# A change to a kernel

A Trainium2 kernel in raw Bass. Each change is traced through the code before it is run; then its result is given, and at the end why.

## The inputs

From the reference program:

~~~python
D_MODEL = 1024
BATCH = 1
SEQ = 512
DEPTH = 2
HEAD_DIM = 64
RET_HEADS = 8
DIL_HEADS = 8
SB_HEADS = D_MODEL // HEAD_DIM
RET_WIDTH = RET_HEADS * HEAD_DIM
DIL_WIDTH = DIL_HEADS * HEAD_DIM
SB_WIDTH = SB_HEADS * HEAD_DIM
HYB_IN = 4 * RET_WIDTH + 3 * DIL_WIDTH
D_FF = 2816
BLOCK = 128
RET_CHUNK = 128
RET_ROPE_THETA = 10000.0
ROPE_THETA = 500000.0
ROPE_DIM = HEAD_DIM // 4
DILATED_PATTERNS = ((128, 1), (512, 4), (2048, 16))
NORM_EPS = 1e-6
GN_EPS = 1e-5
N_EVEN = (DEPTH + 1) // 2
N_ODD = DEPTH // 2
MIX_WIDTH = D_MODEL
POOL_WIDTH = D_MODEL // 2
POOL_WINDOWS = (2, 4, 8, 16)
POOL_GROUPS = len(POOL_WINDOWS)
POOL_GC = POOL_WIDTH // POOL_GROUPS
NSA_HEADS = (MIX_WIDTH - POOL_WIDTH) // HEAD_DIM
KV_GROUPS = 2
HEADS_PER_GROUP = NSA_HEADS // KV_GROUPS
N_BRANCH = 3
CMP_LEN = 32
CMP_STRIDE = 16
SEL_LEN = 64
SEL_TOPN = 16
WINDOW = 512
Q_BLOCK = 128
D_FF_2 = 4 * D_MODEL
ROPE_THETA_2 = 10000.0
EPS = 1e-6
NEG = -1e30
FORCED_SCORE = 1e4
def setup_inputs(seed=0):
    out = dict(first_inputs(seed))
    for name, value in second_inputs(seed + 1).items():
        if name != "x":
            out[name + "_2"] = value
    return out
def setup_inputs(seed=0):
    import zlib
    import numpy as np
    out = dict(_drawn_inputs(seed))
    spreads = {}
    factors = {'ffn1_norm': 3.903,
     'ffn2_norm': 5.185,
     'ret_gn': 6.666,
     'final_norm': 2.67,
     'b_mod_2': 2.736,
     'norm1_2': 6.794,
     'q_norm_2': 8.0,
     'k_norm_2': 8.0}
    for name, (base, spread) in spreads.items():
        noise = np.random.default_rng([zlib.crc32(name.encode()), seed]).standard_normal(out[name].shape)
        drawn = base * np.exp(spread * noise) if base else spread * noise
        out[name] = __import__('jax').numpy.asarray(drawn.astype(out[name].dtype))
    for name, factor in factors.items():
        out[name] = (out[name] * factor).astype(out[name].dtype)
    return out
~~~

## The kernel

This version passes the check below. Parts that the changes do not touch are left out, as marked.

~~~python
from contextlib import ExitStack
import numpy as np
import concourse.bass as bass
from concourse import mybir
P = 128
SEQ = 512
D = 1024
KC = D // P
TB = SEQ // P
HD = 64
DEPTH = 2
D_FF = 2816
# ... lines 13 to 28 left out
PARAM_COLS = {}
# ... lines 30 to 41 left out
NORMS = ["ffn1_0", "mix_0", "ffn2_0", "ffn1_1", "mix_1", "ffn2_1", "final", "n1_0", "n2_0", "n1_1", "n2_1"]
N_PARAM = layout(PARAM_COLS, [
# ... lines 44 to 58 left out
        self.hnorms = 0
        self.order = range(KC)
        self.fresh = False
        self.pending_split = None
# ... lines 63 to 65 left out
        self.deferred = False
# ... lines 67 to 80 left out
        self.mid = None
        self.soon = None
        self.third = None
# ... lines 84 to 90 left out
        self.rewrite = False
# ... lines 92 to 112 left out
def hybrid_stack_kernel(nc, A, out, stop=None):
# ... lines 114 to 176 left out
        for half in range(2):
# ... lines 178 to 187 left out
    with ExitStack() as ctx:
# ... lines 189 to 198 left out
        xT = sb("xT", [P, KC, SEQ])
# ... lines 200 to 218 left out
        params = sb("params", [P, N_PARAM])
# ... lines 220 to 250 left out
        def C(name, lo=0, n=None):
            at, width = CONST_COLS[name]
            return consts[:, at + lo:at + (width if n is None else lo + n)]
        def PR(name, i, n=1):
            at, _ = PARAM_COLS[name]
# ... lines 256 to 262 stand in the diff
            "hn_done", "dv_half", "dv_first", "ff_scaled", "bias_col", "dec_loaded", "ret_s", "ret_p", "ret_o", "ret_copy", "ret_mean", "ret_cen", "ret_gate",
            "ret_y", "att_s", "att_max", "att_exp", "att_t", "att_pt", "att_o", "att_rec", "att_r", "att_rc", "att_w",
            "att_y", "sb_z", "sb_abs", "sb_e", "sb_ln", "sb_sp", "sb_msk", "sb_high", "sb_low", "sb_sum",
            "sb_cut", "sb_a", "sb_exp", "sb_o", "sb_y", "pl_sum", "pl_tail", "pl_x", "pl_mm", "gate_t",
# ... lines 267 to 269 left out
            "v_bd",
        ]:
# ... lines 272 to 278 stand in the diff
            if not isinstance(i, int) or i >= 2:
                sp.wait_ge(s["w_lo_done"], i - 1)
            for dst, src in fill(raw[:, e % 2]):
                sp.dma_start(dst, src).then_inc(w_loaded[e % 2], 16)
        def split_hi(eng, i, e):
            eng.wait_ge(w_loaded[e % 2], i * 16 + (32 - 16 * (e % 2)))
            if not isinstance(i, int) or i >= 2:
                eng.wait_ge(s["slab_used"], i - 1)
            eng.copy(w_hi[:, e % 2], raw[:, e % 2]).then_inc(s["w_hi_done"], 1)
        def split_lo(eng, i, e):
            eng.wait_ge(s["w_hi_done"], i + 1)
            eng.tensor_tensor(w_lo[:, e % 2], raw[:, e % 2], w_hi[:, e % 2].bitcast(F32),
                              ALU.subtract).then_inc(s["w_lo_done"], 1)
        def part_hi(eng, i, part, parts):
            if part == 0:
                eng.wait_ge(w_loaded[i % 2], i * 16 + (32 - 16 * (i % 2)))
                eng.wait_ge(s["slab_used"], i - 1)
            cols = slice(part * SLAB // parts, (part + 1) * SLAB // parts)
            ins = eng.copy(w_hi[:, i % 2, cols], raw[:, i % 2, cols])
            if part == parts - 1:
                ins.then_inc(s["w_hi_done"], 1)
        def part_lo(eng, i, part, parts):
            if part == 0:
                eng.wait_ge(s["w_hi_done"], i + 1)
            cols = slice(part * SLAB // parts, (part + 1) * SLAB // parts)
            ins = eng.tensor_tensor(w_lo[:, i % 2, cols], raw[:, i % 2, cols], w_hi[:, i % 2, cols].bitcast(F32), ALU.subtract)
            if part == parts - 1:
                ins.then_inc(s["w_lo_done"], 1)
            return ins
# ... lines 308 to 322 left out
        def proj_piece_T(pe, e, bank, piece, inc, soon=None, soon_at=2):
            wbuf, hbuf = (w_hi, w_lo), (h_hi, h_lo)
            for k in range(KC):
                for n, (a, b) in enumerate(THREE):
                    at = k * 256 + piece * P
                    mm = pe.matmul(ps[:, bank], wbuf[a][:, e % 2, at:at + P], hbuf[b][:, k],
                                   start=(k == 0 and n == 0), stop=(k == KC - 1 and n == 2))
                if k == soon_at and soon:
                    soon()
            if inc:
                mm.then_inc(s["slab_used"], 1)
        def keep_warm(pe, bank, n=1):
            for _ in range(n):
                pe.matmul(ps[:, bank], h_hi[:, 7, 0:P], h_hi[:, 7], start=True, stop=True)
        def pe_sums(pe, c, j):
            pe.wait_ge(s["sq_done"], c.sq + (4, 4, 6, 8)[j])
            for o in range(2):
                mm = pe.matmul(ps[qk_rows(o), 1], PR("ones", 0, HD), act[:, 2 * j + o], start=(j == 0), stop=(j == 3),
                               skip_group_check=True)
            if j == 3:
                mm.then_inc(s["sums_done"], 1)
                c.sq += KC
        def pe_added_means(pe, c):
            c.added += 1
            pe.wait_ge(s["sq_added"], 3 * c.added)
            for b in range(TB):
                mm = pe.matmul(ps[:, 0, b:b + 1], act[:, 0, b * P:(b + 1) * P], PR("col_d", 3, 1),
                               start=(b == 0), stop=(b == TB - 1), skip_group_check=True)
            mm.then_inc(s["ssq_done"], 1)
            c.sq += KC
        def pe_two_means(pe, c, i):
            pe.wait_ge(s["sq_done"], c.sq + i + 1)
# ... lines 355 to 360 left out
        def pe_fold(pe, c, col, n):
            c.folds += 1
            pe.wait_ge(s["sums_copied"], c.folds)
            for b in range(TB):
                mm = pe.matmul(ps[:, 0, n * b:n * b + n], rstd[:, b * P:(b + 1) * P], PR("col_d", col, n),
                               start=(b == 0), stop=(b == TB - 1), skip_group_check=True)
            mm.then_inc(s["ssq_done"], 1)
        def pe_bcast(pe, c, of=rcol, bank=1, chain=6):
            c.chain += chain
            if c.norm == 1:
                pe.wait_ge(s["consts_loaded"], 16)
            pe.wait_ge(s["norm_chain"], c.chain)
            for b in range(TB):
                mm = pe.transpose(ps[:, bank, b * P:(b + 1) * P], of[:, b:b + 1].to_broadcast([P, P]), C("ident"))
            mm.then_inc(s["bcast_done"], 1)
        def pe_first_proj(pe, c):
            first = c.norm == 1
            if first:
                pe.wait_ge(s["first_lo"], 1)
            else:
                pe.wait_ge(s["w_lo_done"], c.slab + 1)
# ... lines 382 to 388 stand in the diff
                        mm = pe.matmul(ps[:, bank + piece], wbuf[a][:, c.slab % 2, at:at + P], hbuf[b][:, k],
                                       start=(i == 0 and n == 0), stop=(i == KC - 1 and n == 2))
                if i == KC - 1:
                    mm.then_inc(s["slab_used"], 1)
                elif not c.deferred and not c.rewrite:
                    mm.then_inc(s["u_used"], 1)
            for i, k in enumerate(c.order):
                if first and i == KC // 2:
                    pe.wait_ge(s["w_lo_done"], 1)
                chunk(i, k)
                if c.deferred:
                    pass
                elif c.kinds == 2:
# ... lines 402 to 404 left out
                    elif i == 5:
                        pe_bcast(pe, c, r_both, 1, 7)
                elif i == 1:
                    for j in range(4):
                        pe_sums(pe, c, j)
                elif i == 2:
# ... lines 411 to 426 stand in the diff
            c.slab += 1
            c.proj += 1
            if c.deferred:
                return 1
            c.hnorms += 1
            c.rewrite = True
# ... lines 433 to 435 left out
            for i, k in enumerate(c.order):
                chunk(i, k)
                if i == 2 and c.kinds == 2:
                    pe_bcast(pe, c, rcol, 3, 6)
            c.rewrite = False
# ... lines 441 to 445 left out
        def pe_proj(pe, c, n, kind):
# ... lines 447 to 457 left out
            s0, q0 = c.slab, c.proj
            def first_by_piece():
                bank = 4 + 2 * (q0 % 2)
                pe.wait_ge(s["w_lo_half"], c.rewrites)
                pe.wait_ge(s["scaled"], 2 * c.rewrites - 1)
                proj_piece_T(pe, s0, bank, 0, False, lambda: pe.wait_ge(s["w_lo_done"], s0 + 1), 3)
                pe.wait_ge(s["scaled"], 2 * c.rewrites)
                proj_piece_T(pe, s0, bank + 1, 1, True)
            def step(j, e):
                if c.by_piece:
                    c.by_piece = False
                    first_by_piece()
                    return
                pe.wait_ge(s["w_lo_done"], j + (s0 + 1))
                if not isinstance(j, int) or q0 + j >= 2:
                    pe.wait_ge(s["evac_act"], j + (q0 - 1))
                    pe.wait_ge(s["evac_dve"], j + (q0 - 1))
                bank = 4 + 2 * ((q0 + e) % 2)
                if kind == "G":
                    wbuf, hbuf = (w_hi, w_lo), (h_hi, h_lo)
                    for k in range(KC):
                        for m, (a, b) in enumerate(THREE):
                            mm = pe.matmul(ps[0:24, bank], wbuf[a][:, (s0 + e) % 2, k * 256:k * 256 + 24], hbuf[b][:, k],
                                           start=(k == 0 and m == 0), stop=(k == KC - 1 and m == 2))
                    mm.then_inc(s["slab_used"], 1)
                    return
                if kind == "T":
                    soon, c.soon = c.soon, None
                    proj_piece_T(pe, s0 + e, bank, 0, False, soon)
# ... lines 487 to 493 stand in the diff
                for t in range(TB):
                    o = ps[:, bank + t // 2, (t % 2) * 256:(t % 2) * 256 + width]
                    for k in range(KC):
                        for m, (a, b) in enumerate(THREE):
                            mm = pe.matmul(o, hbuf[b][:, k, t * P:(t + 1) * P],
                                           wbuf[a][:, (s0 + e) % 2, k * 256:k * 256 + width],
                                           start=(k == 0 and m == 0), stop=(k == KC - 1 and m == 2))
                    if t == 0 and c.mid:
                        c.mid()
                        c.mid = None
                    elif t == 1 and c.soon:
                        c.soon()
                        c.soon = None
                    elif t == 2 and c.third:
                        c.third()
                        c.third = None
                mm.then_inc(s["slab_used"], 1)
            lo = 0
            if q0 < 2:
                for j in range(2 - q0):
                    step(j, j)
                lo = 2 - q0
            elif (c.soon or begins_early) and n > 1:
                step(0, 0)
                lo = 1
# ... lines 519 to 523 left out
        def dense_T(pe, c, n):
            for _ in range(n):
# ... lines 526 to 528 left out
                bank = 4 + 2 * (c.proj % 2)
# ... lines 530 to 541 left out
        def pe_next_half(pe, c):
            wbuf, hbuf = (w_hi, w_lo), (h_hi, h_lo)
            for j, kind in enumerate("TTVVTT"):
                pe.wait_ge(s["w_lo_done"], c.slab + 1)
                e = c.slab % 2
                for part in range(2):
                    p = 2 * j + part
                    bank = 6 + p % 2
# ... lines 550 to 556 left out
                    for t in (0,) if kind == "T" else (2 * part, 2 * part + 1):
                        for k in range(KC):
                            for m, (a, b) in enumerate(THREE):
                                first, final = k == 0 and m == 0, k == KC - 1 and m == 2
# ... lines 561 to 568 left out
                                if ticks == 48:
                                    mm.then_inc(s["slab_used" if part else "nh_mm"], 1)
# ... lines 571 to 573 left out
        def advance(fill, n):
            for _ in range(n):
                next(fill, None)
# ... lines 577 to 633 left out
        def half_unit(spec, d):
            lo, per = spec["fill"]
# ... lines 636 to 644 left out
        def pe_outp_stick(pe, c, products):
# ... lines 646 to 658 left out
            for d in c.order:
                mm = products(0, 1, d, False, True)
                mm.then_inc(s["slab_used" if d == c.order[-1] else "bank_done"], 1)
# ... lines 662 to 664 left out
        def pe_outp(pe, c, n, after="act"):
            s0, r0 = c.slab, c.outp
# ... lines 667 to 674 left out
            def begin(j):
                pe.wait_ge(s["w_lo_done"], j + (s0 + 1))
# ... lines 677 to 705 left out
            def step(j, e):
                begin(j)
                for half in range(2):
                    for d in range(KC):
                        mm = products(e, half, d, False, False)
                mm.then_inc(s["slab_used"], 1)
            first_then_pairs(pe, 1, n - 1, step)
            begin(n - 1)
            for d in update_order(c):
                products(n - 1, 0, d, False, False)
                mm = products(n - 1, 1, d, False, True)
                mm.then_inc(s["slab_used" if d == update_order(c)[-1] else "bank_done"], 1)
# ... lines 718 to 722 left out
        def beside_proj(eng, c, n, last, step_work, split, a_split=None):
            s0, q0 = c.slab, c.proj
            def step(j, e, more, after=False):
                now = (lambda: split(eng, j + (s0 + 2), s0 + e)) if more else None
                step_work(j, e, 4 + 2 * ((q0 + e) % 2), None if after else now)
                if after and more:
                    now()
# ... lines 730 to 736 stand in the diff
                step(n - 1, n - 1, not last, True)
            c.slab += n
# ... lines 739 to 744 left out
        def a_split_hi(eng, c, j, e, ahead=0):
# ... lines 746 to 758 left out
        def a_split_lo(eng, c, j, e, ahead=0):
# ... lines 760 to 765 left out
        def beside_outp(eng, c, n, last, split, a_split, begun):
            s0 = c.slab
# ... lines 768 to 777 left out
            s0, s1 = c.slab, c.slab + n
            def step(j, e, more, ahead):
                eng.wait_ge(s["slab_used"], j + (s0 + 1))
                if ahead:
                    a_split(eng, c, j + 2, e)
                if more:
                    split(eng, j + (s0 + 2), s0 + e)
# ... lines 785 to 814 left out
        def dve_turn(eng, c, xs, cos, sin, tmp, moved=m_two):
# ... lines 816 to 853 left out
        def dve_hn_factor(eng, c, m, w, col, upto=None, eps=EPS):
            c.hnb += 1
            ms, y, u = (hn_s[0:m, a, 0:w] for a in range(3))
            eng.wait_ge(s["hn_sum"], c.hnb if upto is None else upto)
# ... lines 858 to 906 left out
        def pe_attention(pe, c, spec, beside=None, begun=False, ahead=None):
            n = 4 * len(spec["pairs"])
            lo, per = spec["fill"]
# ... lines 910 to 954 left out
        def act_exp(eng, c, spec, i, heads=range(2)):
# ... lines 956 to 964 left out
        def act_attention(eng, c, spec, hook, begun=False):
            n = 4 * len(spec["pairs"])
            parts = spec["parts"]
            for i in range(-1, n + 1):
# ... lines 969 to 989 left out
                part = i - half_unit(spec, 3)
# ... lines 991 to 1008 left out
        def dve_attention(eng, c, spec, hook, gain, begun=False):
            n = 4 * len(spec["pairs"])
            n_mm = c.oq // 4 * 3
            for i in range(n + 2):
# ... lines 1013 to 1046 left out
                part = i - half_unit(spec, 3) - spec["parts"] - 1
# ... lines 1048 to 1067 left out
        def link(eng, ins, also=None):
            name = "dve_chain" if eng is nc.vector or "Vector" in type(eng).__name__ else "act_chain"
            if also is not None:
# ... lines 1071 to 1075 left out
        def _(sp):
# ... lines 1077 to 1079 left out
            def load_x(part):
                ks = slice(X_PARTS[part], X_PARTS[part + 1])
                sp.dma_start(xT[:, ks], A["xT"][:, ks]).then_inc(x_loaded[part], 16)
            w0, off0 = phases[1][2][0][1:]
            for half, landed in enumerate((s["first_loaded"], w_loaded[0])):
                ks = slice(4 * half, 4 * half + 4)
                for a in range(2):
                    sp.dma_start(raw[:, 0].rearrange("p (k n) -> p k n", n=256)[:, ks, a * P:(a + 1) * P],
# ... lines 1088 to 1102 stand in the diff
            decays_asked = False
            for pi, ph in enumerate(phases):
                if ph[0] == "proj":
# ... lines 1106 to 1129 left out
                elif ph[0] in ("nsa", "dilated") or ph[:2] == ("stick", 1):
# ... lines 1131 to 1137 left out
                    if ph[0] == "nsa":
                        sp.wait_ge(s["x_final"], KC)
                        sp.wait_ge(s["scaled"], 2 * (ph[1] + 1))
                        sp.dma_start(pool_w, A["pool_w_2"][ph[1]].rearrange("g c d -> c g d")).then_inc(s["pool_loaded"], 16)
                        sp.wait_ge(s["rope_moved"], 64 * (8 + 3 * (ph[1] + 1)))
# ... lines 1143 to 1158 left out
                elif ph[0] == "rope" and not decays_asked:
                    decays_asked = True
                    sp.wait_ge(s["x_ready"], KC * sum(q[0] == "outp" for q in phases[:pi]))
                    sp.dma_start(scr[:, 0:8], A["decays"].rearrange("h p t -> p h t")).then_inc(s["dec_loaded"], 16)
                elif ph[0] == "nsa_pre" and ph[2] == 1:
                    l = ph[1]
                    before = phases[:pi]
                    sp.wait_ge(s["x_ready"], KC * sum(q[0] == "outp" for q in before))
                    for g in range(2):
                        rows_g = slice(g * HD, g * HD + HD)
                        sp.dma_start(scr[rows_g, 4:12].rearrange("p a t -> p (a t)").rearrange("p (b l o) -> p b l o", b=2, l=CMP_LEN),
                                     A["cmp_w1_2"][l].rearrange("b (l d) o -> d b l o", d=HD)).then_inc(s["cm_w"], 16)
                        sp.dma_start(w2[rows_g], A["cmp_w2_2"][l].rearrange("b d o -> d b o")).then_inc(s["cm_w"], 16)
            outs = sum(ph[0] == "outp" for ph in phases)
            for i, d in enumerate(last_order):
                sp.wait_ge(s["x_ready"], KC * (outs - 1) + i + 1)
                sp.dma_start(out[:, d], xT[:, d]).then_inc(s["stored"], 16)
            sp.wait_ge(s["stored"], 16 * KC)
# ... lines 1177 to 1206 left out
        def slab_rope(c, j):
            bank = 4 + 2 * ((c.proj - 1) % 2)
# ... lines 1209 to 1254 left out
        def nh_ended(step):
            first = 0 if step == 0 else nh_ticks(step - 1, True)
# ... lines 1257 to 1280 left out
        def beside_projection(eng, c, ph, last, split, mine, name, next_ph=None, only=None):
            for i in range(len(ph[2])) if only is None else [only]:
                eng.wait_ge(s["slab_used"], c.slab + 1)
                bank = 4 + 2 * (c.proj % 2)
# ... lines 1285 to 1293 left out
                if ph[0] == "projG":
                    if mine == 0:
                        eng.copy(gates_T, ps[0:24, bank]).then_inc(s[name], 1)
# ... lines 1297 to 1310 left out
                elif c.first_scaled:
                    l = c.rewrites - 1
                    eng.wait_ge(s["bias_col"], 16)
                    for piece in range(2):
                        dst, _ = evac_projection(ph, i, bank, piece)
# ... lines 1316 to 1341 left out
                if c.factor and mine == 0:
                    eng.wait_ge(s["bcast_done"], c.bcasts)
                    eng.copy(rstd[:, :], ps[:, 3]).then_inc(s["x_factor"], 1)
# ... lines 1345 to 1354 left out
            eng.wait_ge(s["evac_dve"], c.proj)
        @block.tensor
# ... lines 1357 to 1365 stand in the diff
                    c.hnorms += 1
                    c.deferred = is_deferred(ph)
                    c.fresh = True
                    c.kinds = 1 if ph[3] is None else 2
# ... lines 1370 to 1413 left out
                elif ph[0] == "group_norm":
# ... lines 1415 to 1425 left out
                    elif step == 2:
                        def mid():
# ... lines 1428 to 1431 left out
                        def soon():
                            pe_hn_sum(pe, c, [nbuf[:, 0], nbuf[:, 1]], 0)
                        def third():
# ... lines 1435 to 1459 left out
                elif ph[0] == "stick":
                    half = ph[1]
                    u0 = 16 * half
                    q_at, k_at, v_of, _ = sb_homes(half)
                    if half == 0:
                        pe.wait_ge(s["evac_act"], c.proj - 2)
                        pe.wait_ge(s["evac_dve"], c.proj - 2)
                        next_half = pe_next_half(pe, c)
# ... lines 1468 to 1510 left out
                    def sb_o(v):
                        u = u0 + v
                        pair, J = sb_unit(u)
                        pe.wait_ge(s["sb_cut"], 2 * (u + 1))
# ... lines 1515 to 1526 left out
                    for v in range(17):
                        if half and v == 0:
                            advance(next_half, 24)
                        if v + ahead < 16:
                            sb_z(v + ahead)
                        if v < 16:
                            if half == 0:
# ... lines 1534 to 1541 stand in the diff
                                advance(out_half, 6)
                            sb_a(v)
# ... lines 1544 to 1550 stand in the diff
                                advance(out_half, 6)
                        if v:
                            sb_o(v - 1)
# ... lines 1554 to 1596 left out
                elif ph[0] == "nsa_pre":
# ... lines 1598 to 1608 left out
                    if step == 1:
                        pe.wait_ge(s["x_factor"], 1)
# ... lines 1611 to 1661 left out
        def _(eng):
# ... lines 1663 to 1665 left out
            eng.wait_ge(s["first_loaded"], 32)
            eng.copy(w_hi[:, 0, half], raw[:, 0, half]).then_inc(s["first_hi"], 1)
            eng.wait_ge(s["in_loaded"], 16)
            c.pending_split = lambda: split_hi(eng, 1, 1)
            for pi, ph in enumerate(phases):
                last = pi == last_slabs
                if ph[0] == "norm":
                    n = c.norm
                    c.deferred = is_deferred(ph)
                    c.mod = ph[2] if c.deferred else None
                    if ph[3] is not None:
# ... lines 1677 to 1679 left out
                    for i, k in enumerate(c.order):
                        if c.outs:
                            eng.wait_ge(s["x_ready"], KC * (c.outs - 1) + i + 1)
                        elif i in X_PARTS:
                            if i == X_PARTS[2]:
                                eng.wait_ge(w_loaded[0], 32)
# ... lines 1686 to 1696 stand in the diff
                    if ph[3] is not None:
                        eng.wait_ge(s["norm_chain"], c.chain + 2)
                        eng.activation(small[:, 52:56], small[:, 48:52], ACT.Sqrt).then_inc(s["rms_done"], 1)
                        c.chain += 7
                    eng.wait_ge(s["norm_chain"], c.chain + 1)
                    eng.activation(small[:, 52:56], small[:, 48:52], ACT.Sqrt).then_inc(s["rms_done"], 1)
                    c.chain += 6
                    eng.wait_ge(s["bcast_done"], c.bcasts + 1)
                    eng.copy(rstd[:, :], ps[:, 1]).then_inc(s["rstd_done"], 1)
                    c.rstds += 1
                    if not c.deferred:
                        c.hnorms += 1
# ... lines 1709 to 1726 left out
                elif ph[0] == "proj":
                    def work(j, e, bank, split):
# ... lines 1729 to 1733 left out
                        if ph[1] == "swiglu":
                            eng.wait_ge(s["gate_normed"], j + (c.proj - c.relus + 1))
# ... lines 1736 to 1745 left out
                            split()
                    n = len(ph[2])
                    c0 = ph[2][0][2] // P
# ... lines 1749 to 1754 stand in the diff
                    if ph[1] == "swiglu":
                        c.swiglus += n
                    else:
                        c.ffs += n
                elif ph[0] == "outp":
                    if pi + 1 < len(phases) and phases[pi + 1][0] in ("norm", "mods"):
                        eng.preload_act_table_set("sqrt_and_others")
                    beside_outp(eng, c, ph[3], last, split_hi, last_y_hi if ph[5] == "stick" else a_split_hi, ph[5])
# ... lines 1763 to 1765 left out
                    if c.pending_split and phases[pi + 1:] and phases[pi + 1][0] == "proj":
                        c.pending_split()
                        c.pending_split = None
# ... lines 1769 to 1777 left out
                elif ph[0] == "group_norm":
# ... lines 1779 to 1783 left out
                    if step in (0, 1):
                        if step == 1:
                            eng.wait_ge(s["hn_sum"], 1)
                        for i in range(2):
                            g = 2 * step + i
                            eng.wait_ge(s["ret_cen"], g + 1)
                            eng.activation(nbuf[:, i], act[:, g], ACT.Square).then_inc(s["hn_sq"], 1)
# ... lines 1791 to 1821 left out
                elif ph[0] == "stick":
                    half = ph[1]
                    u0, s0 = 16 * half, c.slab
# ... lines 1825 to 1828 left out
                    def sb_logs(v):
# ... lines 1830 to 1834 left out
                        if half and J == 3 and v == 4:
                            eng.wait_ge(s["slab_used"], s0)
# ... lines 1837 to 1865 left out
                    for v in range(16):
# ... lines 1867 to 1870 left out
                        if half == 0:
                            for p in nh_ended(v):
                                if 4 <= p < 8:
                                    if p == 4:
                                        eng.wait_ge(s["mod_row"], 16 * DEPTH * 6)
                                    if p % 2:
                                        eng.wait_ge(s["slab_used"], s0 + p // 2 + 1)
# ... lines 1878 to 1882 left out
                                                      ps[:, 6 + p % 2, b * 256:(b + 1) * 256], rcol[:, t:t + 1])
                                    ins.then_inc(s["nh_v"], 1)
# ... lines 1885 to 1894 stand in the diff
                                split_hi(eng, s0 + 2, s0)
                            if v == 9:
# ... lines 1897 to 1899 left out
                            if v == 12:
                                split_hi(eng, s0 + 3, s0 + 1)
# ... lines 1902 to 1908 left out
                elif ph[0] == "nsa":
# ... lines 1910 to 1924 left out
                    for j in range(2):
                        eng.wait_ge(s["cb_mix"], 4 * l + 2 * order.index(1) + j + 1)
# ... lines 1927 to 1939 left out
                elif ph[0] == "nsa_pre":
                    l, step = ph[1:]
                    def squares(chunk):
                        eng.wait_ge(s["evac_act"], c.proj)
                        eng.wait_ge(s["evac_dve"], c.proj)
                        for i in range(2):
                            eng.activation(nbuf[:, i], act[:, chunk + i], ACT.Square).then_inc(s["hn_sq"], 1)
# ... lines 1947 to 1963 left out
                    elif step == 3:
# ... lines 1965 to 1968 left out
                        eng.activation(k_cmp[:, 1, 0:N_CMP], ps[:, 2, 64:64 + N_CMP], ACT.Square).then_inc(s["hn_sq"], 1)
# ... lines 1970 to 1975 left out
                            eng.copy(k_cmp[(1 - g) * HD:(2 - g) * HD, 1, 0:N_CMP],
                                     k_cmp[g * HD:(g + 1) * HD, 0, 0:N_CMP]).then_inc(s["kd_copy"], 1)
# ... lines 1978 to 1984 stand in the diff
                    dst = m_in[:, k % 2, 0:width]
                    if rows_of > 1:
# ... lines 1987 to 2025 left out
            for g in range(DEPTH * 6):
                l, part = g // 6, g % 6
# ... lines 2028 to 2072 left out
            eng.wait_ge(s["consts_loaded"], 16)
# ... lines 2074 to 2117 left out
        def _(eng):
            c = Cursor()
            eng.memset(nbuf[:, 0], 0.0).then_inc(s["zeroed"], 1)
            half = slice(0, SLAB // 2)
            eng.wait_ge(s["first_hi"], 1)
            eng.tensor_tensor(w_lo[:, 0, half], raw[:, 0, half], w_hi[:, 0, half].bitcast(F32), ALU.subtract
                              ).then_inc(s["first_lo"], 1)
            eng.wait_ge(s["in_loaded"], 16)
# ... lines 2126 to 2133 left out
            for pi, ph in enumerate(phases):
                last = pi == last_slabs
                if ph[0] == "norm":
# ... lines 2137 to 2149 left out
                    def low(i, k):
                        eng.wait_ge(s["h_hi_done"], KC * c.hnorms + i + 1)
                        eng.scalar_tensor_tensor(h_lo[:, k], xT[:, k], norm_gain(ph, k), h_hi[:, k].bitcast(F32),
                                                 ALU.mult, ALU.subtract).then_inc(s["h_lo_done"], 1)
                    for i, k in enumerate(c.order):
# ... lines 2155 to 2158 left out
                        if n == 0 and i == X_PARTS[2] + 1:
                            eng.wait_ge(s["w_hi_done"], 1)
                            rest = slice(SLAB // 2, SLAB)
                            eng.tensor_tensor(w_lo[:, 0, rest], raw[:, 0, rest], w_hi[:, 0, rest].bitcast(F32),
# ... lines 2163 to 2169 stand in the diff
                            eng.tensor_tensor(act[:, 0:half], act[:, 0:half], act[:, half:2 * half], ALU.add
                                              ).then_inc(s["sq_added"], 1)
# ... lines 2172 to 2177 stand in the diff
                    ms, y, u, ss = (small[:, 48 + 4 * a:52 + 4 * a] for a in range(4))
                    def factor(to):
                        c.roots += 1
                        eng.wait_ge(s["rms_done"], c.roots)
                        link(eng, eng.reciprocal(y, y), "norm_chain")
                        link(eng, eng.tensor_tensor(u, ms, y, ALU.mult), "norm_chain")
                        link(eng, eng.tensor_tensor(u, u, y, ALU.mult), "norm_chain")
                        link(eng, eng.tensor_scalar(u, u, -0.5, 1.5, ALU.mult, ALU.add), "norm_chain")
                        link(eng, eng.tensor_tensor(to, y, u, ALU.mult), "norm_chain")
                    eng.wait_ge(s["ssq_done"], n + 1)
                    if ph[3] is None:
                        link(eng, eng.tensor_scalar(ms, ps[:, 0, 0:TB], EPS, None, ALU.add), "norm_chain")
# ... lines 2190 to 2195 stand in the diff
                        link(eng, eng.tensor_scalar(ss, means[:, 0], EPS, EPS, ALU.add, ALU.mult), "norm_chain")
                        link(eng, eng.tensor_tensor(ms, ss, means[:, 1], ALU.add), "norm_chain")
                        factor(r_both)
                        link(eng, eng.tensor_scalar(ms, means[:, 0], EPS, None, ALU.add), "norm_chain")
                        factor(rcol[:, :])
                        c.bcasts += 1
                    if not c.deferred:
                        c.hnorms += 1
                        m = c.hnorms
                        l, part = ph[2]
# ... lines 2206 to 2208 left out
                        def full(i):
                            k = c.order[i]
                            if i >= 2:
                                eng.wait_ge(s["h_lo_done"], KC * m + i - 1)
                            eng.scalar_tensor_tensor(nbuf[:, i % 2], xT[:, k], gmod[:, l, part // 3, k:k + 1], rstd[:, :],
                                                     ALU.mult, ALU.mult).then_inc(s["h_full"], 1)
                        def low(i):
# ... lines 2216 to 2218 left out
                            eng.scalar_tensor_tensor(h_lo[:, k], nbuf[:, i % 2], mods[:, at:at + 1],
                                                     h_hi[:, k].bitcast(F32), ALU.add, ALU.subtract
                                                     ).then_inc(s["h_lo_done"], 1)
# ... lines 2222 to 2226 left out
                        if ph[3] is not None:
                            def final(half, gain=ph[3] * KC):
                                eng.wait_ge(s["x_factor"], 1)
                                for k in range(4 * half, 4 * half + 4):
                                    eng.scalar_tensor_tensor(xT[:, k], xT[:, k], PR("norms", gain + k), rstd[:, :],
                                                             ALU.mult, ALU.mult).then_inc(s["x_final"], 1)
# ... lines 2233 to 2235 left out
                elif ph[0] == "proj":
                    def work(j, e, bank, split):
# ... lines 2238 to 2240 left out
                        if ph[1] == "swiglu":
                            eng.wait_ge(s["slab_used"], j + (c.slab + 1))
                            eng.tensor_tensor(st[:, 0:SEQ], ps[:, bank], rstd[:, :], ALU.mult).then_inc(s["gate_normed"], 1)
                            eng.tensor_tensor(st[:, SEQ:], ps[:, bank + 1], rstd[:, :], ALU.mult).then_inc(s["up_normed"], 1)
# ... lines 2245 to 2250 left out
                        else:
                            eng.wait_ge(s["slab_used"], j + (c.slab + 1))
                            eng.tensor_tensor(st[:, 0:SEQ], ps[:, bank], rstd[:, :], ALU.mult)
                            eng.tensor_tensor(st[:, SEQ:], ps[:, bank + 1], rstd[:, :], ALU.mult).then_inc(s["ff_scaled"], 1)
# ... lines 2255 to 2269 left out
                elif ph[0] == "outp":
# ... lines 2271 to 2276 left out
                    def update(i, ph=ph, order=c.order, base=base, slabs=c.slab):
# ... lines 2278 to 2283 left out
                        if i < KC - 1:
                            eng.wait_ge(s["bank_done"], base + i + 1)
# ... lines 2286 to 2380 left out
                elif ph[0] == "stick":
                    half = ph[1]
                    u0, s0 = 16 * half, c.slab
                    q_at, k_at, _, y_at = sb_homes(1)
# ... lines 2385 to 2411 left out
                    def sb_cut(v):
                        u = u0 + v
                        for o in range(2):
                            eng.wait_ge(s["sb_exp"], 2 * u + o + 1)
                            w = sb_w(u, o, P)
                            eng.tensor_tensor(w, w, C("strict"), ALU.min).then_inc(s["sb_cut"], 1)
# ... lines 2418 to 2430 left out
                    def next_half_T(p):
                        if p % 2:
                            eng.wait_ge(s["slab_used"], (s0 - 6 if half else s0) + p // 2 + 1)
                        else:
                            eng.wait_ge(s["nh_mm"], p // 2 + 1)
                        at = q_at + p if p < 4 else k_at + p - 8
                        eng.scalar_tensor_tensor(act[:, at], ps[:, 6 + p % 2], HD ** -0.5 if p < 4 else 1.0, rstd[:, :],
                                                 ALU.mult, ALU.mult).then_inc(s["nh_t"], 1)
                    def out_part(d):
                        if d % 4 == 3:
                            eng.wait_ge(s["slab_used"], s0 + d // 4 + 1)
                        else:
                            eng.wait_ge(s["oq_mm"], c.oq // 4 * 3 + d // 4 * 3 + d % 4 + 1)
                        eng.scalar_tensor_tensor(xT[:, d], ps[:, 7], 1.0, xT[:, d], ALU.mult, ALU.add
                                                 ).then_inc(s["oq_x"], 1)
                    def out_more(d):
                        if d == KC - 1:
                            eng.wait_ge(s["slab_used"], s0 + 3)
                        else:
                            eng.wait_ge(s["om_mm"], d + 1)
                        eng.scalar_tensor_tensor(xT[:, d], ps[:, 7], 1.0, xT[:, d], ALU.mult, ALU.add
                                                 ).then_inc(s["om_x"], 1)
                    for v in range(ahead):
                        sb_softplus(v)
# ... lines 2455 to 2471 stand in the diff
                        if v % 4 == 0 and v:
                            sb_y((u0 + v) // 4 - 1)
                        if v < 16 and half == 0:
                            for p in nh_ended(v):
                                if p < 4 or p >= 8:
                                    next_half_T(p)
# ... lines 2478 to 2485 stand in the diff
                                    eng.wait_ge(s["sb_y"], 4)
                                    eng.tensor_tensor(h_lo[:, 4 + g], act[:, g], h_hi[:, 4 + g].bitcast(F32), ALU.subtract
                                                      ).then_inc(s["oq_lo"], 1)
                            if v == 7:
                                split_lo(eng, s0 + 2, s0)
# ... lines 2491 to 2495 left out
                            if v == 13:
                                split_lo(eng, s0 + 3, s0 + 1)
# ... lines 2498 to 2506 left out
                elif ph[0] == "nsa":
# ... lines 2508 to 2538 left out
                    for j in range(2):
                        eng.wait_ge(s["cb_mix"], 4 * l + 2 * mix_order(c).index(0) + j + 1)
# ... lines 2541 to 2568 left out
                    eng.wait_ge(s["x_final"], KC)
# ... lines 2570 to 2712 left out
def kernel(**inputs):
# ... lines 2714 to 2717 left out
    A = {n: nc.dram_tensor(f"in_{n}", a.shape, mybir.dt.from_np(a.dtype), kind="ExternalInput").ap()
# ... lines 2719 to 2723 left out
~~~

## The check

Each version is built for the chip and then run in the instruction-level simulator with its race detector on. The run must end, and the outputs must be finite and agree with the reference within bounds. A version can fail by a data race, a semaphore race, a deadlock, NaN or inf, wrong values, a read of memory that it has not written, or a refusal by the build. The simulator fills memory that was never written with NaN and refuses most reads of bytes that still belong to an earlier tile. The race detector takes semaphore waits and drains, with what follows from them, as order. Queue order serves between TensorE's matmuls and transposes, except in the row-tile case below; on another engine it does not order a compute instruction's write after an earlier compute instruction's read, whatever the distance. It also counts as data races, when nothing orders them, two engines on one PSUM bank and 32-partition quadrant, reads included; two matmuls from different row tiles of one tiling mode into one bank and quadrant; and two Pool instructions in which different Q7 cores both read or both write the same 16 partitions, the cores being counted from each operand's start partition. A wait on an engine's compute instruction covers its earlier compute instructions. Most reads of SBUF or PSUM bytes last written under another tensor's name are refused, padding included.

## Change 1, to the kernel above

~~~diff
--- before.py
+++ after.py
@@ -256,7 +256,7 @@
             return params[:, at + i:at + i + n]
         s = {}
         for name in [
-            "in_loaded", "first_loaded", "first_hi", "first_lo", "zeroed", "consts_loaded", "bank_done", "bcast_done", "gate_normed", "norm_chain", "x_final", "x_factor", "w_hi_done",
+            "in_loaded", "rest_loaded", "first_loaded", "first_hi", "first_lo", "zeroed", "consts_loaded", "bank_done", "bcast_done", "gate_normed", "norm_chain", "x_final", "x_factor", "w_hi_done",
             "w_lo_done", "slab_used", "evac_act", "evac_dve", "a_hi_done", "a_lo_done", "up_normed", "x_ready",
             "sq_done", "sq_added", "sums_done", "sums_copied", "ssq_done", "rms_done", "rstd_done", "h_full", "u_used", "w_lo_half", "gm_joined", "scaled", "pool_loaded", "h_hi_done", "h_lo_done", "rope_cos",
             "rope_rot", "rope_moved", "rope_sin", "rope_done", "hn_sq", "hn_sum", "hn_ms", "hn_rms", "hn_chain", "hn_bcast",
@@ -272,7 +272,8 @@
             s[name] = sem(name)
         w_loaded = [sem("w_loaded_even"), sem("w_loaded_odd")]
         x_loaded = [sem("x_loaded_0"), sem("x_loaded_1"), sem("x_loaded_2"), sem("x_loaded_3")]
-        X_PARTS = (0, 1, 3, 5, KC)
+        X_PARTS = (0, 1, 2, 4, KC)
+        N_GAINS = len(NORMS) * KC
         sem_mod_even, sem_mod_odd = sem("mod_loaded_even"), sem("mod_loaded_odd")
         block = ctx.enter_context(nc.Block())
         def load_slab(sp, i, e, fill):
@@ -382,7 +383,7 @@
             def chunk(i, k):
                 bank = 4 + 2 * (c.proj % 2)
                 wbuf, hbuf = (w_hi, w_lo), (h_hi, h_lo)
-                pe.wait_ge(s["h_lo_done"], KC * (c.hnorms - 1) + (i if c.rewrite else max(i, 1)) + 1)
+                pe.wait_ge(s["h_lo_done"], KC * (c.hnorms - 1) + (i if c.rewrite or first else max(i, 1)) + 1)
                 for piece in range(2):
                     at = k * 256 + piece * P
                     for n, (a, b) in enumerate(THREE):
@@ -411,16 +412,14 @@
                     pe_fold(pe, c, 0, 1)
                 elif i == 4:
                     pe_bcast(pe, c)
-                if first and i == 4:
-                    for j in range(3):
-                        pe_sums(pe, c, j)
-                elif first and i == 7:
-                    pe_sums(pe, c, 3)
-                elif c.deferred and not first and i == 7:
+                if c.deferred and not first and i == 7:
                     pe_added_means(pe, c)
             if first:
-                c.soon = lambda: pe_fold(pe, c, 0, 1)
-                c.mid = lambda: pe_bcast(pe, c)
+                def means():
+                    pe.wait_ge(s["rest_loaded"], 16)
+                    pe_added_means(pe, c)
+                c.mid = means
+                c.third = lambda: pe_bcast(pe, c)
             elif c.deferred:
                 c.soon = lambda: pe_bcast(pe, c)
             c.fresh = False
@@ -487,7 +486,8 @@
                     if c.mid:
                         c.mid()
                         c.mid = None
-                    proj_piece_T(pe, s0 + e, bank + 1, 1, True)
+                    third, c.third = c.third, None
+                    proj_piece_T(pe, s0 + e, bank + 1, 1, True, third, 3)
                     return
                 width = 256
                 wbuf, hbuf = (w_hi, w_lo), (h_hi, h_lo)
@@ -730,7 +730,7 @@
             if a_split is None:
                 run_steps(eng, c, n, last, step)
             else:
-                step(0, 0, True)
+                step(0, 0, s0 > 0)
                 first_then_pairs(eng, 1, n - 1, lambda j, e: step(j, e, True))
                 a_split(eng, c, 0, 0, n)
                 a_split(eng, c, 1, 1, n)
@@ -1088,15 +1088,16 @@
                                  rows(w0)[:, ks, a * off0:a * off0 + P]).then_inc(landed, 16)
                 load_x(2 * half)
                 if half == 0:
-                    sp.dma_start(params[:, :], A["params"]).then_inc(s["in_loaded"], 16)
+                    sp.dma_start(params[:, 0:N_GAINS], A["params"][:, 0:N_GAINS]).then_inc(s["in_loaded"], 16)
                 load_x(2 * half + 1)
+            sp.dma_start(params[:, N_GAINS:], A["params"][:, N_GAINS:]).then_inc(s["rest_loaded"], 16)
             def load(n, fill):
                 s0 = c.slab
-                lo = min(max(0, 2 - s0), n)
+                lo = min(max(0, 3 - s0), n)
                 for j in range(lo):
                     if s0 + j > 0:
                         load_slab(sp, s0 + j, s0 + j, lambda dst: fill(dst, j))
-                    if s0 + j == 1:
+                    if s0 + j == 2:
                         sp.dma_start(consts[:, :], A["consts"]).then_inc(s["consts_loaded"], 16)
                 first_then_pairs(sp, lo, n, lambda j, e: load_slab(sp, j + s0, s0 + e, lambda dst: fill(dst, j)))
                 c.slab += n
@@ -1357,9 +1358,8 @@
         def _(pe):
             c = Cursor()
             pe.wait_ge(s["zeroed"], 1)
-            for _ in range(7):
+            for _ in range(5):
                 pe.matmul(ps[:, 2], nbuf[:, 0, 0:P], nbuf[:, 0], start=True, stop=True)
-            pe.wait_ge(s["in_loaded"], 16)
             for ph in phases:
                 if ph[0] == "norm":
                     c.norm += 1
@@ -1534,8 +1534,8 @@
                                 if v == 0:
                                     wait_projections(pe, c)
                                 advance(next_half, 39 if v == 0 else 7)
-                            elif v == 1:
-                                advance(next_half, 12)
+                            elif v in (1, 2):
+                                advance(next_half, 12 - 3 * v)
                             elif v >= 12:
                                 advance(out_more, 6)
                             elif v >= 4:
@@ -1544,7 +1544,7 @@
                             if half == 0:
                                 advance(next_half, 6)
                             elif v == 0:
-                                advance(next_half, 12)
+                                advance(next_half, 9)
                             elif v >= 12:
                                 advance(out_more, 6)
                             elif v >= 4:
@@ -1686,11 +1686,14 @@
                                 eng.copy(w_hi[:, 0, SLAB // 2:], raw[:, 0, SLAB // 2:]).then_inc(s["w_hi_done"], 1)
                             eng.wait_ge(x_loaded[X_PARTS.index(i)], 16)
                         eng.mul(h_hi[:, k], xT[:, k], norm_gain(ph, k)).then_inc(s["h_hi_done"], 1)
-                        eng.activation(act[:, i], xT[:, k], ACT.Square).then_inc(s["sq_done"], 1)
+                        if n:
+                            eng.activation(act[:, i], xT[:, k], ACT.Square).then_inc(s["sq_done"], 1)
                     if c.pending_split:
                         c.pending_split()
                     c.pending_split = None
-                    if n == 0 or not c.deferred and ph[3] is None:
+                    if n == 0:
+                        split_hi(eng, 2, 2)
+                    if not c.deferred and ph[3] is None:
                         c.folds += 1
                         eng.wait_ge(s["sums_done"], c.folds)
                         eng.copy(rstd[:, :], ps[:, 1]).then_inc(s["sums_copied"], 1)
@@ -1749,6 +1752,7 @@
                     if c.mod:
                         eng.wait_ge(s["bias_col"], 16 * (3 + 4 * c.mod[0] + 2 * (c0 // FF2_HALF)))
                     if c.proj == 0:
+                        eng.wait_ge(s["rest_loaded"], 16)
                         eng.activation(c_act[:, :], PR("c", 0, KC), ACT.Silu).then_inc(s["mod_silu"], 1)
                     c.relus = c.proj - c.swiglus
                     beside_proj(eng, c, n, last, work, split_hi, a_split_hi)
@@ -1885,10 +1889,11 @@
                                 if p % 2:
                                     split_hi(eng, s0 + p // 2 + 2, s0 + p // 2)
                         else:
-                            if v == 1:
+                            if v in (4, 5):
+                                for part in (2 * v - 8, 2 * v - 7):
+                                    part_hi(eng, s0 + 1, part, 4)
+                            if v in (2, 3):
                                 eng.wait_ge(s["slab_used"], s0)
-                                split_hi(eng, s0 + 1, s0 + 1)
-                            if v in (2, 3):
                                 for g in (2 * v - 4, 2 * v - 3):
                                     eng.copy(h_hi[:, 4 + g], act[:, g]).then_inc(s["oq_hi"], 1)
                             if v == 7:
@@ -1978,7 +1983,11 @@
         @block.gpsimd
         def _(eng):
             loaded = [sem_mod_even, sem_mod_odd]
-            eng.wait_ge(s["in_loaded"], 16)
+            for k in range(KC):
+                if k in X_PARTS:
+                    eng.wait_ge(x_loaded[X_PARTS.index(k)], 16)
+                eng.tensor_tensor(act[:, k], xT[:, k], xT[:, k], ALU.mult).then_inc(s["sq_done"], 1)
+            eng.wait_ge(s["rest_loaded"], 16)
             eng.wait_ge(s["mod_silu"], 1)
             def accumulate(g, src, col, width=D, rows_of=1, quiet=None):
                 def load_rows(k):
@@ -2163,7 +2172,10 @@
                                               ALU.subtract).then_inc(s["w_lo_done"], 1)
                     low(KC - 1, c.order[KC - 1])
                     c.pending = None
-                    if c.deferred and n:
+                    if n == 0:
+                        c.pending_split()
+                        c.pending_split = None
+                    if c.deferred:
                         eng.wait_ge(s["sq_done"], c.sq + KC)
                         for half in (4, 2, 1):
                             c.added += 1
@@ -2172,6 +2184,8 @@
                             if half > 1:
                                 eng.wait_ge(s["sq_added"], c.added)
                     c.sq += KC
+                    if n == 0:
+                        split_lo(eng, 2, 2)
                     if c.pending_split:
                         c.pending_split()
                     c.pending_split = None
@@ -2190,6 +2204,7 @@
                         factor(rcol[:, :])
                         if n == 0:
                             eng.wait_ge(s["consts_loaded"], 16)
+                            eng.wait_ge(s["rest_loaded"], 16)
                         c.bcasts += 1
                     else:
                         means = ps[:, 0, 0:2 * TB].rearrange("p (b a) -> p a b", a=2)
@@ -2455,17 +2470,18 @@
                     c.base = 12 * half
                     for v in range(17):
                         if half:
-                            if v < 2:
-                                next_half_T(10 + v)
+                            if v in (0, 3):
+                                next_half_T(10 + v // 3)
                             for d in om_ended(v, 0):
                                 out_more(d)
                         if v + ahead < 16:
                             sb_softplus(v + ahead)
                         if v < 16:
-                            sb_cut(v)
                             if half:
                                 for d in oq_ended(v, 1):
                                     out_part(d)
+                            sb_cut(v)
+                            if half:
                                 for d in om_ended(v, 1):
                                     out_more(d)
                             sb_low(v + 1)
@@ -2478,8 +2494,9 @@
                                 if p % 2:
                                     split_lo(eng, s0 + p // 2 + 2, s0 + p // 2)
                         elif v < 16:
-                            if v == 1:
-                                split_lo(eng, s0 + 1, s0 + 1)
+                            if v in (5, 6):
+                                for part in (2 * v - 10, 2 * v - 9):
+                                    part_lo(eng, s0 + 1, part, 4)
                             if v in (2, 3):
                                 for g in (2 * v - 4, 2 * v - 3):
                                     eng.wait_ge(s["oq_hi"], 4 * (c.oq // KC) + g + 1)
~~~

### Trace

1. Hunks in order.
- New semaphore `rest_loaded`.
- `X_PARTS` becomes (0, 1, 2, 4, 8); `N_GAINS` = 11 * 8 = 88.
- `chunk` waits for exactly i + 1 low halves in the first norm.
- First projection: `pe_sums` and `pe_fold` go; `c.mid` is now `means` (bank 0) and `c.third` the broadcast (bank 1).
- The "T" step takes `c.third` inside piece 1, after k = 3.
- `beside_proj` skips the split of step 0 when s0 = 0.
- SP: `params` in two DMAs; slabs 0 to 2 unrolled, consts after slab 2.
- PE: five warm matmuls, no `in_loaded` wait.
- Stick half 1: `next_half` advances are respread.
- ACT norm 0: no squares, `split_hi(eng, 2, 2)` added, no sums copy.
- ACT silu waits for `rest_loaded`.
- ACT stick: slab s0+1 split by parts at v = 4, 5.
- Pool: eight squares into `act`.
- DVE norm 0: early `pending_split`, add tree, `split_lo(eng, 2, 2)`, a `rest_loaded` wait.
- DVE stick: part 11 at v = 3, `out_part` before `sb_cut`, slab s0+1 by parts at v = 5, 6.

2. Params. The early readers are `norm_gain` on ACT and DVE, after `in_loaded`. Columns 0 to 87 hold the gains only if "norms" comes first in the layout; those layout lines are left out, though `N_GAINS` has exactly the gains' count. The other printed early readers are `PR("col_d", 3, 1)`, behind `pe.wait_ge(s["rest_loaded"], 16)` in `means`, and `PR("c", 0, KC)`, behind its own new wait. DVE and Pool also wait for it. PE's warm matmuls read only `nbuf`, covered by `zeroed`. The two DMAs write disjoint columns.

3. x parts. `load_x` writes chunks 0, 1, 2–3 and 4–7. ACT waits at i = 0, 1, 2, 4 with index 0, 1, 2, 3. At i = 2 ACT waits `w_loaded[0]` ≥ 32, copies the second half of slab 0 and raises `w_hi_done` to 1. DVE takes it at i = 3 and raises `w_lo_done` to 1. PE uses chunks 0–3 from the first half (`first_lo`), then waits `w_lo_done` ≥ 1 at i = 4. The counts fit. `chunk` waits for h_lo 1 to 8, and each chunk reads only the k whose count it has.

4. Pool squares. Is the operand legal? A multiply of SBUF fp32 into SBUF is elementwise Pool work and touches no PSUM. Each `act[:, k]` is written after its `x_loaded` wait, over disjoint chunks. DVE reads after `sq_done` ≥ 0 + 8, which can only be Pool's eight increments. ACT's next squares need `x_ready`, produced by DVE after that wait, so two sources never meet one wait. DVE's later writes to `xT` also follow that wait, so Pool's reads are ordered before them.

5. Add tree. Halves 4, 2, 1 raise `sq_added` to 1, 2, 3, with a wait between levels. PE's `pe_added_means` sets added = 1 and waits for 3. PE and ACT both drop one `folds` in norm 0, and `sums_done` and `sums_copied` drop one increment each, so later counts agree. `c.sq` grows by 8 in both PE and DVE. Column 3 of `col_d` is the one this helper already uses for later deferred norms.

6. Does the start deadlock? SP loads slab 1, then slab 2 after `w_lo_done` ≥ 1 (step 3), then consts. ACT does `split_hi` of slab 1, then slab 2: `w_loaded[0]` ≥ 2*16 + 32 = 64, that is two DMAs more, and `slab_used` ≥ 1. PE raises that at the end of slab 0, needing only h_lo 8 and `w_lo_done` 1. DVE gives all h_lo first, then slab 1's low half (`w_hi_done` 2), the tree, then slab 2's low half (`w_hi_done` 3). PE's slab 1 needs `w_lo_done` 2, runs `means` between its pieces, and raises `ssq_done` to 1. DVE then writes the chain, ACT takes the root, and the chain reaches 1 + 5 = 6. The broadcast in `third` waits 6 and consts. None of these needs slab 1's end, so no cycle.

7. Overwrites. Slab 2 goes into `w_hi[:, 0]` after `slab_used` ≥ 1; the low half follows through `w_hi_done` ≥ 3. The load into `raw[:, 0]` waits the low split of slab 0. Slab 4 waits `w_lo_done` ≥ 3. `step(0, 0, s0 > 0)` keeps slab 2 from being split twice: with s0 = 0 step 0 passes `None`, a value `work` already gets from a step with `after`. Step 1 then splits slab 3. `first_then_pairs` starting from 3 is left out, but other calls start it at 1, so an odd start is in use.

8. PSUM. During slab 1, projections use banks 6 and 7, means bank 0, broadcast bank 1; separate accumulation groups stay in separate banks. DVE reads bank 0 after `ssq_done`, ACT reads bank 1 after `bcast_done`. Could another `c.third` be taken by the new "T" path? Group norm's mid, soon, third order matches the t = 0, 1, 2 calls of the other branch. Which projection follows is left out.

9. Stick, tick counts. Old half 1: 24 + 12 + 12 = 48. New: 24 at the top, 9 at v = 0, 9 at v = 1, 6 at v = 2, again 48. So part 11 ends before `sb_a(2)`, raising `slab_used` to s0. DVE's part 11 at v = 3 waits (s0-6) + 5 + 1 = s0, which fits. Bank 7 is next used by `out_half` from v = 4; its opening wait is left out. If its first products needed all four `oq_lo`, the last two of these come after part 11 on DVE; a wait on `nh_t` would serve as well.

10. ACT in half 1 waits `slab_used` ≥ s0 at v = 2 before overwriting `h_hi[:, 4 + g]`. PE's tick precedes `sb_a(2)`, so PE at v = 2 does not need ACT's copy. A second waiter is in `sb_logs`: `if half and J == 3 and v == 4`. It is met at loop v = 4 - ahead, and `ahead` is left out. With ahead 2 it is met at v = 2, after PE's `sb_z(4)`, and PE moves on. With a larger `ahead`, PE's `sb_z(5)` could precede the release; it would hang if its bank needed unit 4 drained, which printed lines do not show.

11. Slab s0+1. `part_hi` part 0 at v = 4 waits loaded and `slab_used` ≥ s0; part 3 at v = 5 raises `w_hi_done` to s0+2. DVE's part 0 at v = 5 waits s0+2, and ACT needs nothing DVE issues after that wait. Part 3 at v = 6 raises `w_lo_done`. `out_half` uses 12 ticks per v from v = 4, one d each, so d = 4, the first of slab s0+1, falls at v = 8. In time. Slab s0+2 follows at v = 7, so the counts stay in order.

12. `out_part` before `sb_cut(v)`: PE ends d at its second site of v, after `sb_a(v)` and before `sb_o(v - 1)`, which needs `sb_cut(v - 1)`. No wait on `sb_cut(v)` precedes it, so no cycle.

13. Weighing. No printed line gives a race or a certain hang. The riskiest new access is slab 2's early write over `w_hi[:, 0]`, closed by `slab_used` ≥ i - 1. What remains is the later release of part 11 against the unseen `ahead` and the opening of `out_half`. The forecast is a pass, with a hang or bank conflict in stick half 1 as the remaining risk.

Verdict before the run: it passes the check (chance of passing: 75 in 100).

### Result

The version passed the check. It also gave the right result on a Trainium2 chip.

## Why change 1 passed

A near version failed with a semaphore race:

~~~text
SemaphoreRace: Activation (I-10754) waits for semaphore $100 in_loaded >= 16, which can be met by SP (I-95) (incremented it to 16) and also by SP (I-101) (incremented it to 32): on hardware the wait may pass after either.
~~~

From that version to this one:

~~~diff
--- before.py
+++ after.py
@@ -257,5 +257,5 @@
         s = {}
         for name in [
-            "in_loaded", "first_loaded", "first_hi", "first_lo", "zeroed", "consts_loaded", "bank_done", "bcast_done", "gate_normed", "norm_chain", "x_final", "x_factor", "w_hi_done",
+            "in_loaded", "rest_loaded", "first_loaded", "first_hi", "first_lo", "zeroed", "consts_loaded", "bank_done", "bcast_done", "gate_normed", "norm_chain", "x_final", "x_factor", "w_hi_done",
             "w_lo_done", "slab_used", "evac_act", "evac_dve", "a_hi_done", "a_lo_done", "up_normed", "x_ready",
             "sq_done", "sq_added", "sums_done", "sums_copied", "ssq_done", "rms_done", "rstd_done", "h_full", "u_used", "w_lo_half", "gm_joined", "scaled", "pool_loaded", "h_hi_done", "h_lo_done", "rope_cos",
@@ -417,5 +417,5 @@
             if first:
                 def means():
-                    pe.wait_ge(s["in_loaded"], 32)
+                    pe.wait_ge(s["rest_loaded"], 16)
                     pe_added_means(pe, c)
                 c.mid = means
@@ -1091,5 +1091,5 @@
                     sp.dma_start(params[:, 0:N_GAINS], A["params"][:, 0:N_GAINS]).then_inc(s["in_loaded"], 16)
                 load_x(2 * half + 1)
-            sp.dma_start(params[:, N_GAINS:], A["params"][:, N_GAINS:]).then_inc(s["in_loaded"], 16)
+            sp.dma_start(params[:, N_GAINS:], A["params"][:, N_GAINS:]).then_inc(s["rest_loaded"], 16)
             def load(n, fill):
                 s0 = c.slab
@@ -1753,5 +1753,5 @@
                         eng.wait_ge(s["bias_col"], 16 * (3 + 4 * c.mod[0] + 2 * (c0 // FF2_HALF)))
                     if c.proj == 0:
-                        eng.wait_ge(s["in_loaded"], 32)
+                        eng.wait_ge(s["rest_loaded"], 16)
                         eng.activation(c_act[:, :], PR("c", 0, KC), ACT.Silu).then_inc(s["mod_silu"], 1)
                     c.relus = c.proj - c.swiglus
@@ -1988,5 +1988,5 @@
                     eng.wait_ge(x_loaded[X_PARTS.index(k)], 16)
                 eng.tensor_tensor(act[:, k], xT[:, k], xT[:, k], ALU.mult).then_inc(s["sq_done"], 1)
-            eng.wait_ge(s["in_loaded"], 32)
+            eng.wait_ge(s["rest_loaded"], 16)
             eng.wait_ge(s["mod_silu"], 1)
             def accumulate(g, src, col, width=D, rows_of=1, quiet=None):
@@ -2205,5 +2205,5 @@
                         if n == 0:
                             eng.wait_ge(s["consts_loaded"], 16)
-                            eng.wait_ge(s["in_loaded"], 32)
+                            eng.wait_ge(s["rest_loaded"], 16)
                         c.bcasts += 1
                     else:
~~~

The start is where it could most easily have broken. `params` now arrives in two DMAs that SP issues without a wait between them, while ACT and DVE wait for the first with `eng.wait_ge(s["in_loaded"], 16)`. What keeps this right is `sp.dma_start(params[:, N_GAINS:], A["params"][:, N_GAINS:]).then_inc(s["rest_loaded"], 16)`: the second DMA has its own semaphore, and its readers wait for `rest_loaded` at 16.

In the near version both DMAs raised `in_loaded`. The message shows ACT's I-10754 waiting for 16, which SP's I-95 (to 16) or I-101 (to 32) can meet. I-95 is likely the gains DMA and I-101 the rest; the message gives no operands. The later readers waited for 32, which needs both, but the gains wait could pass on a mixture.

The deciding rule is in the message: a wait must not be satisfiable by different unordered increments. The Trainium skill's DMA page agrees: with two DMAs in flight on one semaphore, the later one's engine completions can fill the count before the first has landed, so the gains could be read stale. That on the chip was not run. Before the change `params` came in one DMA, so `in_loaded` had a single source.

The trace in hindsight. Step 2 comes nearest to the deciding point: it assigns the late readers it names to `rest_loaded`, but closes on "The two DMAs write disjoint columns", which is not what the near version broke; that one shared a semaphore, and the trace never asks why the name must be separate. Step 4 asks that question for `sq_done`. The tick count in step 9 (24 + 9 + 9 + 6 = 48) recounts correctly.

Steps 2, 7, 9, 10, 11 and 12 rest partly on left-out lines: the params layout, `first_then_pairs`, the opening of `out_half`, `ahead`, the ticks per d and the waits of `sb_a`. The result settles that none of these breaks this version in the check, and the chip run gave the right result.

To carry over. When one load is split into two DMAs that may be in flight together, check that a wait for the first alone counts a semaphore the second does not raise; disjoint destinations do not make a shared count safe.
